# A change to a kernel

A Trainium2 kernel in raw Bass. Each change is traced through the code before it is run; then its result is given, and at the end why.

## The inputs

From the reference program:

~~~python
D_MODEL = 2048
BATCH = 1
SEQ = 256
DEPTH = 2
CHUNK = 64
Q_BLOCK = 128
N_MEM = 256
MAX_OFFSET = 4096
H_A = 4
DK_A = 64
DV_A = 2 * DK_A
H_B = 6
D_B = 128
FORGET_BIAS_CENTRE = 2.0
H_C = 6
Q_LORA = 512
KV_LORA = 256
D_NOPE = 64
D_ROPE = 32
DV_C = 128
ROPE_THETA = 10000.0
D_MIX = H_A * DV_A + H_B * D_B + H_C * DV_C
SPLIT_SIZES = (H_A * 2 * DK_A, H_A * 2 * DK_A, H_A * DV_A,
               H_B * D_B, H_B * D_B, H_B * D_B, H_B,
               Q_LORA, KV_LORA, D_ROPE)
D_IN = 2 * H_A * 2 * DK_A + H_A * DV_A + 3 * H_B * D_B + H_B + Q_LORA + KV_LORA + D_ROPE
N_BUCKETS = 32
MAX_DISTANCE = 512
H_X = 4
D_X = 128
D_FF = 4096
CONV_W = 3
EPS = 1e-6
NEG_INF = -1e30
kernel_name = "hymba_style_diff_fox_mla_streaming_trunk"
_drawn_inputs = setup_inputs
def setup_inputs(seed: int = 0) -> dict:
    key = jax.random.key(seed)
    ks = jax.random.split(key, 22)
    f32 = jnp.float32
    def nrm(k, shape, scale):
        return jax.random.normal(k, shape, f32) * scale
    def gain(k, shape):
        return 1.0 + 0.05 * jax.random.normal(k, shape, f32)
    x = nrm(ks[0], (BATCH, SEQ, D_MODEL), 1.0)
    mem = nrm(ks[1], (BATCH, N_MEM, D_MODEL), 1.0)
    offset = jax.random.randint(ks[2], (BATCH, 1), 0, MAX_OFFSET, dtype=jnp.int32)
    positions = offset + jnp.arange(SEQ, dtype=jnp.int32)[None, :]
    rel_bias = nrm(ks[3], (N_BUCKETS, H_A), 0.5)
    w_in = nrm(ks[4], (DEPTH, D_MODEL, D_IN), D_MODEL ** -0.5)
    b_forget = FORGET_BIAS_CENTRE + 0.5 * jax.random.normal(ks[5], (DEPTH, H_B), f32)
    lam = nrm(ks[6], (DEPTH, 4, DK_A), 0.1)
    q_norm = gain(ks[7], (DEPTH, Q_LORA))
    kv_norm = gain(ks[8], (DEPTH, KV_LORA))
    w_uq = nrm(ks[9], (DEPTH, Q_LORA, H_C * (D_NOPE + D_ROPE)), Q_LORA ** -0.5)
    w_ukv = nrm(ks[10], (DEPTH, KV_LORA, H_C * (D_NOPE + DV_C)), KV_LORA ** -0.5)
    head_norm = gain(ks[11], (DEPTH, D_MIX))
    w_out = nrm(ks[12], (DEPTH, D_MIX, D_MODEL), D_MIX ** -0.5)
    norm_gains = gain(ks[13], (DEPTH, 6, D_MODEL))
    mem_norm = gain(ks[14], (DEPTH, D_MODEL))
    wq_x = nrm(ks[15], (DEPTH, D_MODEL, H_X * D_X), D_MODEL ** -0.5)
    wkv_x = nrm(ks[16], (DEPTH, D_MODEL, 2 * H_X * D_X), D_MODEL ** -0.5)
    wo_x = nrm(ks[17], (DEPTH, H_X * D_X, D_MODEL), (H_X * D_X) ** -0.5)
    w_up = nrm(ks[18], (DEPTH, D_MODEL, 2 * D_FF), D_MODEL ** -0.5)
    conv_w = nrm(ks[19], (DEPTH, CONV_W, 2 * D_FF), CONV_W ** -0.5)
    conv_b = nrm(ks[20], (DEPTH, 2 * D_FF), 0.02)
    w_down = nrm(ks[21], (DEPTH, D_FF, D_MODEL), D_FF ** -0.5)
    return {"x": x, "mem": mem, "positions": positions, "rel_bias": rel_bias,
            "w_in": w_in, "b_forget": b_forget, "lam": lam, "q_norm": q_norm,
            "kv_norm": kv_norm, "w_uq": w_uq, "w_ukv": w_ukv, "head_norm": head_norm,
            "w_out": w_out, "norm_gains": norm_gains, "mem_norm": mem_norm,
            "wq_x": wq_x, "wkv_x": wkv_x, "wo_x": wo_x, "w_up": w_up,
            "conv_w": conv_w, "conv_b": conv_b, "w_down": w_down}
def setup_inputs(seed=0):
    import zlib
    import numpy as np
    out = dict(_drawn_inputs(seed))
    spreads = {}
    factors = {'conv_b': 2.82}
    for name, (base, spread) in spreads.items():
        noise = np.random.default_rng([zlib.crc32(name.encode()), seed]).standard_normal(out[name].shape)
        drawn = base * np.exp(spread * noise) if base else spread * noise
        out[name] = jnp.asarray(drawn.astype(out[name].dtype))
    for name, factor in factors.items():
        out[name] = (out[name] * factor).astype(out[name].dtype)
    return out
~~~

## The kernel

This version passes the check below. Parts that the changes do not touch are left out, as marked.

~~~python
from contextlib import ExitStack
import numpy as np
import concourse.bass as bass
from concourse import mybir
F32 = mybir.dt.float32
F32R = mybir.dt.float32r
BF16 = mybir.dt.bfloat16
I32 = mybir.dt.int32
ALU = mybir.AluOpType
ACT = mybir.ActivationFunctionType
AX = mybir.AxisListType.X
P = 128
D, SEQ, DEPTH = 2048, 256, 2
TB = SEQ // P
KC = D // P
H_A, DK_A, H_B, D_B, H_C = 4, 64, 6, 128, 6
Q_LORA, KV_LORA, D_NOPE, D_ROPE = 512, 256, 64, 32
D_FF, H_X, D_X, CHUNK = 4096, 4, 128, 64
DQ_C = D_NOPE + D_ROPE
EPS, NEG = 1e-6, -1e30
HEADS = H_A + H_B + H_C
HR = D_ROPE // 2
C_QA, C_KA, C_VA, C_QB, C_KB, C_VB = 0, 512, 1024, 1536, 2304, 3072
C_F, C_CQ, C_CKV = 3840, 3846, 4358
PW = 1024
RAW = 8
SPL = 4
W_IN_GROUPS = [
# ... lines 29 to 37 left out
N_IN = sum(g[2] for g in W_IN_GROUPS)
P_OUT = N_IN
P_MEMK = P_OUT + 32
P_WQ = P_MEMK + 8
P_MEMV = P_WQ + 8
P_WO = P_MEMV + 8
P_UP = P_WO + 8
UPG = 16
P_DOWN = P_UP + 8 * UPG
NPIECES = P_DOWN + 64
assert NPIECES % RAW == 0 and all(p % RAW == 0 for p in (P_OUT, P_MEMK, P_WQ, P_MEMV, P_WO, P_UP, P_DOWN))
G_OUT = len(W_IN_GROUPS)
G_MEMK, G_WQ, G_MEMV, G_WO, G_DOWN, NGROUPS = G_OUT + 4, G_OUT + 6, G_OUT + 8, G_OUT + 9, G_OUT + 13, G_OUT + 17
HEAD_ORDER = [10, 11, 12, 13, 14, 15, 4, 5, 6, 7, 8, 9, 0, 1, 2, 3]
OUT_HEAD = 6
OUT_ORDER = ([(0, j) for j in range(OUT_HEAD)] + [(1, j) for j in range(OUT_HEAD)]
# ... lines 54 to 56 left out
NCOL = CCONV + 16 * UPG
RBF, RINIT = 0, H_B
NROW = RINIT + 2
NEAR = [1, 2, 3, 4, 5, 6, 7, 8, 14, 23, 39, 64, 108, 182, 305]
EDGES = [-t + 1 for t in NEAR] + NEAR
EDGE_ROWS = 32
NEVER = -3.0e38
C_INV, C_EDGE, C_PLUS, C_MINUS, C_SEL, C_H1 = 0, D_ROPE // 2, D_ROPE // 2 + 1, D_ROPE // 2 + 5, D_ROPE // 2 + 9, D_ROPE // 2 + 25
C_FSGN = C_H1 + DEPTH * KC
C_FSUB, C_FLO, C_FA, C_FONE, C_FNEG, C_FPOS = [C_FSGN + 1 + i for i in range(5)] + [C_FSGN + 6 + H_B]
NCONST = C_FPOS + H_B
BIAS_ROUNDS = [(0, i, 4, P) for i in range(2)] + [(1, i, 2, SEQ) for i in range(4)]
RSQRT_BITS = float(0x5f3759df)
SQ_DB = float(np.float32(np.sqrt(D_B)))
HEAD_SEQ = [("C", h) for h in range(H_C)] + [("B", h) for h in range(H_B)] + [("A", h) for h in range(H_A)]
def jobs_of(n):
    return [(n, m) for m in range(2 if HEAD_SEQ[n][0] == "A" else 1)]
JOB = {}
# ... lines 75 to 77 left out
BATCHES = {H_A + H_B: (HEADS, H_C - 1), H_A: (H_A + H_B, H_C + H_B - 1), 0: (H_A, HEADS - 1)}
LAYER_TURN = [
# ... lines 80 to 91 left out
    ("x_rstd", 0), ("split", 8), ("split", 9)]
def layer_steps(layer):
    after = {}
    def at(p, *steps):
        after.setdefault(p, []).extend(steps)
# ... lines 97 to 188 left out
        steps.extend(sorted(after.get(p, []), key=lambda s: s[0] != "evac"))
# ... lines 190 to 208 left out
LAST_BY_TILE = 16 - SPL
H1_BEFORE = 4
LAYER_STEPS = [layer_steps(layer) for layer in range(DEPTH)]
STEPS = LAYER_STEPS[-1]
def piece_group(p):
    for gi, (_, _, n, _, _) in enumerate(W_IN_GROUPS):
        if p < n:
            return gi, p
        p -= n
def piece_width(p):
    if p >= N_IN:
        return PW
    gi, j = piece_group(p)
    _, kind, _, ch, w = W_IN_GROUPS[gi]
    return ch * w
BANKED = ("latent_T", "latent_qk_T", "head_T", "O", "T", "forget_scan", "R", "mem_T", "h1", "h1_0", "h1_1", "h2", "h3", "XS", "XT", "XO", "bias")
def bank_items():
    items = [(-1, ("h1", i)) for i in range(H1_BEFORE)]
    for layer in range(DEPTH):
        for s in LAYER_STEPS[layer]:
            if s[0] in BANKED:
                items.append((layer, s))
            elif s[0] == "S":
                items += [(layer, ("S", j)) for j in jobs_of(s[1])]
    return items
ITEM = {key: w for w, key in enumerate(bank_items())}
LAST_ITEMS = {(layer, b): max((w, key) for key, w in ITEM.items() if key[0] == layer and w % 4 == b)[1]
              for layer in range(DEPTH) for b in range(4)}
GROUP = {g[0]: i for i, g in enumerate(W_IN_GROUPS)}
GROUP_END = {}
# ... lines 239 to 250 left out
T_GROUPS = [i for i, g in enumerate(W_IN_GROUPS) if g[1] == "T"] + [G_MEMK, G_MEMK + 1, G_WQ, G_WQ + 1]
T_BEFORE = dict(zip(T_GROUPS, [None] + T_GROUPS))
LATENT_CHUNKS = [[0, 1], [2], [3], [4], [5]]
TSPLITTED = ("latent_T", "head_T", "mem_T", "h1", "h1_0", "h1_1", "h2", "h3", "XO")
TSPLIT = {key: n for n, key in enumerate(k for k in ITEM if k[1][0] in TSPLITTED)}
class Steps:
    def __init__(self, eng, sem):
        self.eng, self.sem, self.n = eng, sem, 0
    def done(self, ins):
        ins.then_inc(self.sem, 1)
        self.n += 1
        self.eng.wait_ge(self.sem, self.n)
def build(nc, stream, x_in, mem_in, pos_in, consts_in, cols_in, rows_in, lam_in, gains_in, out):
    with ExitStack() as ctx:
        def sem(name):
            return ctx.enter_context(nc.semaphore(name))
        base = (nc.sbuf_base + 31) // 32 * 32
        K = 1024
        def sb(name, shape, off, dt=F32):
            n = int(np.prod(shape[1:])) * (2 if dt == BF16 else 4)
            assert base + off + n <= nc.sbuf_usable_end, (name, off, n)
            return nc.alloc_sbuf_tensor_at(name, shape, dt, offset=base + off)
# ... lines 273 to 278 left out
        BIG = 112 * K
# ... lines 280 to 323 left out
        y_f = sb("y_f", [P, 8, TB, 256], 96 * K)
        SCR = 176 * K
# ... lines 326 to 340 left out
        def small(name, shape, dt=F32):
            t = sb(name, shape, off[0], dt)
            off[0] += (int(np.prod(shape[1:])) * 4 + 31) // 32 * 32
            return t
# ... lines 345 to 362 left out
        rtmp = small("rtmp", [P, 32])
        rst = small("rst", [P, 32])
        rst_x = small("rst_x", [P, TB])
        rst_m = small("rst_m", [P, TB])
# ... lines 367 to 381 left out
        ps = ctx.enter_context(nc.psum_tensor("ps", [P, 8, 512], F32))
# ... lines 383 to 387 left out
        split_free = sem("split_free")
# ... lines 389 to 396 left out
        mem_sq = sem("mem_sq")
        memv_first = sem("memv_first")
        vx_first = sem("vx_first")
        lat_sq = sem("lat_sq")
        rstx_ready = sem("rstx_ready")
        rstm_ready = sem("rstm_ready")
        y_sq = sem("y_sq")
        y_half = sem("y_half")
        down_first = sem("down_first")
        x_tile0 = sem("x_tile0")
        out_ready = sem("out_ready")
        gain_here = sem("gain_here")
        par_here = sem("par_here")
        mem_here = sem("mem_here")
        first_here = sem("first_here")
        setup_pool = sem("setup_pool")
        setup_dve = sem("setup_dve")
        setup_act = sem("setup_act")
        tab_ready = sem("tab_ready")
        rst_ready = sem("rst_ready")
        up_sum = sem("up_sum")
        up_tap = sem("up_tap")
        bias_done = sem("bias_done")
        lam_prod_ready = sem("lam_prod_ready")
        lam_exp_ready = sem("lam_exp_ready")
        c_scaled = sem("c_scaled")
        k_cat_ready = sem("k_cat_ready")
        f_abs = sem("f_abs")
        f_exp = sem("f_exp")
        f_one = sem("f_one")
        f_ln = sem("f_ln")
# ... lines 428 to 447 left out
        dve_step = sem("dve_step")
# ... lines 449 to 454 left out
        def acc_slot(l, g):
            return (l * NGROUPS + g) % 2
        def acc_read(l, g):
            return acc_free[acc_slot(l, g)], (l * NGROUPS + g) // 2 + 2
        def item_read(l, item):
            w = ITEM[(l, item)]
            return bank_free[w % 4], w // 4 + 2
        def item_done(l, item):
            return bank_done, ITEM[(l, item)] + 1
        def x_block(l, k, i):
            return x_ready, l * 24 + (8 + 8 * k + i + 1)
        def pieces_used(l, p):
            return split_free, l * NPIECES + (SPL + p)
        def score_tile_slot(n):
            return JOB[(n, 0)] % 3
        def acc(l, g, b):
            return ps[:, 2 * acc_slot(l, g) + b, :]
        def bank(l, item):
            return ps[:, 4 + ITEM[(l, item)] % 4, :]
        def tsplit_job(item, layer):
            kind, i = item
            two = [2 * i, 2 * i + 1]
            if kind in ("h1", "h1_0", "h1_1"):
                at = C_H1 + layer * KC
                return h_t, two, [consts[:, at + c:at + c + 1] for c in two]
            if kind == "h2":
# ... lines 481 to 491 left out
        bias_hbm0 = nc.dram_tensor("bias_hbm0", (4 * H_A, 4, 8 * P), F32, kind="Internal").ap()
        bias_hbm1 = nc.dram_tensor("bias_hbm1", (4 * H_A, 4, 8 * SEQ), F32, kind="Internal").ap()
        block = ctx.enter_context(nc.Block())
        @block.sync
        def _(sp):
            sp.dma_start(pos_i[:], pos_in).then_inc(first_here, 16)
            xs = x_in.rearrange("(t p) d -> p t d", p=P)
            for j in range(RAW):
                if j < 4:
                    cs = slice(512 * j, 512 * j + 512)
                    sp.dma_start(x[:, :, cs], xs[:, :, cs]).then_inc(x_here[j], 16)
                sp.dma_start(raw[:, j, :], stream[j]).then_inc(landed[j], 16)
            rounds = NPIECES // RAW
            narrow_rounds = 1 + max(p // RAW for p in range(N_IN) if piece_width(p) < PW)
            for l in range(DEPTH):
                for r in range(1 if l == 0 else l * rounds, l * rounds + narrow_rounds):
                    for j in range(RAW):
                        w = piece_width((r - l * rounds) * RAW + j)
                        sp.wait_ge(lo_ready, r * RAW + (j + 1 - RAW))
                        sp.dma_start(raw[:, j, 0:w], stream[r * RAW + j][:, 0:w]).then_inc(landed[j], 16)
                with sp.Fori(l * rounds + narrow_rounds, (l + 1) * rounds) as r:
                    for j in range(RAW):
                        sp.wait_ge(lo_ready, r * RAW + (j + 1 - RAW))
                        sp.dma_start(raw[:, j, :], stream[r * RAW + j]).then_inc(landed[j], 16)
            for tb in range(TB):
                for k in range(4):
                    sp.wait_ge(out_ready, 4 * tb + k + 1)
                    cs = slice(512 * k, 512 * k + 512)
                    sp.dma_start(out[tb * P:(tb + 1) * P, cs], x[:, tb, cs]).then_inc(stored, 16)
            sp.wait_ge(stored, 128)
        @block.tensor
        def _(pe):
            pe.sem_inc(split_free, SPL)
            def x_transposes(b, i):
                for kk in range(2):
                    for tb in range(TB):
                        mm = pe.transpose(b[:, kk * SEQ + tb * P:kk * SEQ + (tb + 1) * P],
                                          x[:, tb, (2 * i + kk) * P:(2 * i + kk + 1) * P], ident[:])
                mm.then_inc(bank_done, 1)
            pe.wait_ge(setup_pool, 1)
            for i in range(H1_BEFORE):
                pe.wait_ge(x_here[i // 2], 16)
                pe.wait_ge(bank_free[i % 4], i // 4 + 1)
                x_transposes(ps[:, 4 + i % 4, :], i)
            for l in range(DEPTH):
                def take_bank(item):
                    w = ITEM[(l, item)]
                    pe.wait_ge(bank_free[w % 4], w // 4 + 1)
                    return bank(l, item)
                def take_acc(g, later=0):
                    pe.wait_ge(acc_free[acc_slot(l, g)], later + ((l * NGROUPS + g) // 2 + 1))
                def take_piece(p):
                    pe.wait_ge(lo_ready, l * NPIECES + p + 1)
                def nat_mm(g, slot, c0, src, chunks, width, first, last, col=0, woff=0, tbs=range(TB)):
                    hi = w_hi[:, slot, woff:woff + len(chunks) * width].rearrange("p (c n) -> p c n", n=width)
                    lo = w_lo[:, slot, woff:woff + len(chunks) * width].rearrange("p (c n) -> p c n", n=width)
                    for j, c in enumerate(chunks):
                        f, e = first and j == 0, last and j == len(chunks) - 1
                        for tb in tbs:
                            dst = acc(l, g, tb)[:, col:col + width]
# ... lines 552 to 557 left out
                def t_mm(g, slot, src, chunks, first, last):
                    hi = w_hi[:, slot, :].rearrange("p (c n) -> p c n", n=256)
                    lo = w_lo[:, slot, :].rearrange("p (c n) -> p c n", n=256)
                    for j, c in enumerate(chunks):
                        f, e = first and j == 0, last and j == len(chunks) - 1
                        for nt in range(2):
                            pe.matmul(acc(l, g, nt), hi[:, j, nt * P:(nt + 1) * P], src[:, c, :, :],
                                      start=f, stop=False, skip_group_check=True)
                        for nt in range(2):
                            mm = pe.matmul(acc(l, g, nt)[:, SEQ:2 * SEQ], lo[:, j, nt * P:(nt + 1) * P], src[:, c, 0, :],
                                           start=False, stop=e, skip_group_check=True)
                    return mm
                def tile_ready(item):
                    pe.wait_ge(*item_read(l, item))
                def w_in_piece(p):
# ... lines 573 to 585 left out
                    else:
                        if gi == 0:
                            pe.wait_ge(*item_read(-1 if l == 0 and j < H1_BEFORE else l, ("h1", j)))
                        mm = nat_mm(gi, p % SPL, 0, h_t, [2 * j, 2 * j + 1], width, j == 0, j == n - 1)
                    mm.then_inc(split_free, 1)
# ... lines 591 to 607 left out
                def piece(p):
                    if p < P_OUT:
                        w_in_piece(p)
                    elif p < P_MEMK:
                        k, j = OUT_ORDER[p - P_OUT]
                        if j == 0:
                            take_acc(G_OUT + k)
                        take_piece(p)
                        tile_ready(("head_T", j))
                        nat_mm(G_OUT + k, p % SPL, 0, o_t, HEAD_ORDER[2 * j:2 * j + 2], 512, j == 0, j == 7).then_inc(split_free, 1)
                    elif p < P_MEMV:
                        k, j = (p - P_MEMK) // 4, (p - P_MEMK) % 4
                        src, tiles = (m_t, "mem_T") if k < 2 else (h2_t, "h2")
                        if j == 0:
                            take_acc(G_MEMK + k)
                        take_piece(p)
                        for t in range(2):
                            tile_ready((tiles, 2 * j + t))
                        t_mm(G_MEMK + k, p % SPL, src, range(4 * j, 4 * j + 4), j == 0, j == 3).then_inc(split_free, 1)
                    elif p < P_WO:
                        j = p - P_MEMV
                        if j == 0:
                            take_acc(G_MEMV)
                        take_piece(p)
                        if j < 7:
                            nat_mm(G_MEMV, p % SPL, 0, m_t, [2 * j, 2 * j + 1], 512, j == 0, False).then_inc(split_free, 1)
                        else:
                            nat_mm(G_MEMV, p % SPL, 0, m_t, [2 * j, 2 * j + 1], 512, False, True, tbs=(0,)).then_inc(memv_first, 1)
                            nat_mm(G_MEMV, p % SPL, 0, m_t, [2 * j, 2 * j + 1], 512, False, True, tbs=(1,)).then_inc(split_free, 1)
                    elif p < P_UP:
                        k, j = (p - P_WO) // 2, (p - P_WO) % 2
                        if j == 0:
                            take_acc(G_WO + k)
                        take_piece(p)
                        tile_ready(("XO", 2 * j + 1))
                        nat_mm(G_WO + k, p % SPL, 0, xo_t, [2 * j, 2 * j + 1], 512, j == 0, j == 1).then_inc(split_free, 1)
                    else:
                        j = p - P_UP
                        if j == 0:
                            for g in (G_WO + 2, G_WO + 3):
                                pe.wait_ge(*acc_read(l, g))
                            pe.wait_ge(up_free[0], l * (UPG // 2) + 1)
                        tile_ready(("h3", j))
                        up_piece(0, j, p)
                def down_tile(g, p, j, tb):
                    take_piece(p)
                    mm = nat_mm(g, p % SPL, 0, act_t, [2 * j, 2 * j + 1], 512, False, j == 15, tbs=(tb,))
                    if tb == 1:
                        mm.then_inc(split_free, 1)
                    elif j == 15:
                        mm.then_inc(down_first, 1)
                def x_tile(step):
                    kind, i = step
                    if kind == "h1" and l == 0:
                        pe.wait_ge(x_here[i // 2], 16)
                        pe.wait_ge(x_ready, 8)
                    elif kind == "h1":
                        pe.wait_ge(*x_block(l - 1, 2, i))
                    else:
                        pe.wait_ge(*x_block(l, {"h2": 0, "h3": 1}[kind], i))
                    x_transposes(take_bank(step), i)
# ... lines 669 to 868 left out
        def _(act):
            def split_hi(slot, rslot, landed_count, piece_count, width=PW):
                act.wait_ge(landed[rslot], landed_count)
                act.wait_ge(split_free, piece_count)
                act.activation(w_hi[:, slot, 0:width], raw[:, rslot, 0:width], ACT.Copy).then_inc(hi_ready, 1)
            act.dma_start(consts[:], consts_in).then_inc(first_here, 16)
            def hi_tile(dst, chunks, gains, b):
                for kk, c in enumerate(chunks):
                    kw = {} if gains is None else {"scale": gains[kk]}
                    ins = act.activation(dst[:, c, 0, :], b[:, kk * SEQ:(kk + 1) * SEQ], ACT.Copy, **kw)
                ins.then_inc(tsplit_hi, 1)
            def hi_half(dst, chunks, gains, b, tb):
                for kk, c in enumerate(chunks):
                    ins = act.activation(dst[:, c, 0, tb * P:(tb + 1) * P], b[:, kk * P:(kk + 1) * P], ACT.Copy, scale=gains[kk])
                ins.then_inc(tsplit_hi, 1)
# ... lines 884 to 891 left out
            for l in range(DEPTH):
                def split(p):
                    w = piece_width(p % NPIECES)
                    split_hi(p % SPL, p % RAW, (l * (NPIECES // RAW) + p // RAW + 1) * 16, l * NPIECES + p + 1, w)
                def split_dyn(p0, j, i, per):
                    q = p0 + j
                    split_hi(q % SPL, q % RAW, (l * (NPIECES // RAW) + i * (per // RAW) + (q // RAW + 1)) * 16,
                             l * NPIECES + i * per + (q + 1))
                def read_bank(item):
                    act.wait_ge(*item_done(l, item))
                    return bank(l, item)
                def free_bank(ins, item):
                    ins.then_inc(bank_free[ITEM[(l, item)] % 4], 1)
                def tsplit(item):
                    b = read_bank(item)
                    if item[0] in ("h1_0", "h1_1"):
                        hi_half(*tsplit_job(item, l), b, int(item[0][3]))
                    else:
                        hi_tile(*tsplit_job(item, l), b)
                def group_done(g, dyn=0):
                    act.wait_ge(*pieces_used(l, dyn + GROUP_END[g]))
                def x_stats(k, half):
                    act.wait_ge(x_ready, l * 24 + (4 + 4 * half + 8 * k))
                    if half == 1:
                        act.wait_ge(x_sq, l * 6 + (2 * k + 1))
                    for tb in range(TB):
                        ins = act.activation(junk[:, 1024 * tb:1024 * tb + 1024], x[:, tb, 1024 * half:1024 * half + 1024],
                                             ACT.Square, accum_out=xsq[:, tb, half:half + 1])
                    ins.then_inc(x_sq, 1)
                def t_evac_lo(g):
                    group_done(g)
                    if T_BEFORE[g] is not None:
                        act.wait_ge(*acc_read(l, T_BEFORE[g]))
                    act.activation(t_lo[:], ps[:, 2 * acc_slot(l, g):2 * acc_slot(l, g) + 2, SEQ:2 * SEQ], ACT.Copy).then_inc(t_lo_ready, 1)
                def y_squares(g, yk):
                    group_done(g)
                    if yk > 0:
                        act.wait_ge(y_sq, l * 24 + 2 * yk)
                    for tb in range(TB):
                        if tb == 1:
                            act.wait_ge(y_half, l * 11 + yk + 1)
                        act.activation(junk[:, 512 * tb:512 * tb + 512], acc(l, g, tb), ACT.Square,
                                       accum_out=ysq[:, tb, yk % 4:yk % 4 + 1]).then_inc(y_sq, 1)
                def y_square(layer, tb):
                    if tb == 0:
                        act.wait_ge(down_first, layer + 1)
                    else:
                        act.wait_ge(*pieces_used(layer, NPIECES))
                    act.wait_ge(y_sq, layer * 24 + 22)
                    act.activation(junk[:, 512 * tb:512 * tb + 512], acc(layer, G_DOWN + 3, tb), ACT.Square,
                                   accum_out=ysq[:, tb, 3:4]).then_inc(y_sq, 1)
                def load_params():
                    act.wait_ge(x_ready, l * 24 + 8)
                    act.dma_start(cols[:], cols_in[l]).then_inc(par_here, 16)
                    act.dma_start(rows[:], rows_in[l].partition_broadcast(P)).then_inc(par_here, 16)
                    act.dma_start(lam_row[:], lam_in[l].partition_broadcast(P)).then_inc(par_here, 16)
                if l == 0:
                    load_params()
                for step in LAYER_STEPS[l]:
# ... lines 951 to 957 left out
                    elif kind == "evac":
# ... lines 959 to 965 left out
                        if gi == G_MEMV:
                            act.wait_ge(rstm_ready, l + 1)
                            act.wait_ge(memv_first, l + 1)
                            act.activation(vx[:, 0, :], acc(l, gi, 0), ACT.Copy, scale=rst_m[:, 0:1]).then_inc(vx_first, 1)
                            group_done(gi)
                            act.activation(vx[:, 1, :], acc(l, gi, 1), ACT.Copy, scale=rst_m[:, 1:2]).then_inc(acc_free[acc_slot(l, gi)], 1)
                            continue
                        if gi >= G_MEMK:
# ... lines 974 to 1009 left out
                    elif kind == "bias":
                        i = step[1]
                        b = read_bank(step)
                        dst = bias_raw0[:, i, :] if i < 2 else bias_raw1[:, i - 2, :]
                        act.activation(dst, b, ACT.Copy).then_inc(bias_out, 1)
                        act.wait_ge(bias_out, i + 1)
                        act.sem_inc(bank_free[ITEM[(l, step)] % 4], 1)
# ... lines 1017 to 1066 left out
                    elif kind == "mem_stats":
                        tb = step[1]
                        act.wait_ge(mem_here, l * 16 + 16)
                        act.wait_ge(y_sq, l * 24 + 4)
                        if tb == 1:
                            act.wait_ge(mem_sq, l * 2 + 1)
# ... lines 1073 to 1085 left out
                    elif kind == "latent_qk_T":
# ... lines 1087 to 1090 left out
                        act.activation(qc_t[0:DQ_C, h, :], b[0:DQ_C, 0:SEQ], ACT.Copy)
                        free_bank(act.activation(kc_t[0:DQ_C, h, :], b[0:DQ_C, SEQ:2 * SEQ], ACT.Copy), step)
                    elif step == ("forget", "exp"):
                        act.wait_ge(f_abs, l + 1)
                        act.activation(e_f[:], e_f[:], ACT.Exp, scale=-1.0).then_inc(f_exp, 1)
                    elif step == ("forget", "ln"):
                        act.wait_ge(f_one, l + 1)
# ... lines 1098 to 1106 left out
                    elif kind == "T":
                        n = step[1]
                        b = read_bank(step)
                        if n >= 1:
                            act.wait_ge(*item_done(l, ("O", n - 1)))
                        free_bank(act.activation(p_t[:], b[:, 0:384], ACT.Copy), step)
                def up_split(i, half, j):
                    split_dyn(P_UP + 8 * half + SPL, j, i, 16)
                def up_tail(i, half, j):
                    g = i * 2 + half
                    if j == 0:
                        act.wait_ge(*pieces_used(l, i * 16 + (P_UP + 8 * half + 8)))
                        act.wait_ge(up_free[1 - half], l * (UPG // 2) + i + (1 + half))
                        act.activation(up_lo[:], ps[:, 4 * half:4 * half + 4, SEQ:2 * SEQ], ACT.Copy).then_inc(up_lo_ready, 1)
                    if j == 3:
                        act.wait_ge(up_conv_ready, l * UPG + g + 1)
                        act.activation(up_g[:], up_c[:, 0:2, :], ACT.Gelu_apprx_tanh).then_inc(up_gelu_ready, 1)
                    if j == 5:
                        act.wait_ge(up_mul_ready, l * UPG + g + 2)
                        act.activation(act_t[:, bass.ds(2 * g, 2), 0, :], up_a[:], ACT.Copy).then_inc(up_hi_ready, 1)
                with act.Fori(0, UPG // 2 - 1) as i:
                    for j in range(8):
# ... lines 1129 to 1136 left out
                for j in range(8):
                    split(P_DOWN + SPL + j)
                    up_tail(UPG // 2 - 1, 1, j)
                act.wait_ge(act_ready, l * UPG + UPG)
                act.dma_start(gain_f[:], gains_in[l * 3 + 2].partition_broadcast(P)).then_inc(gain_here, 16)
                for j in range(8, 16):
                    split(P_DOWN + SPL + j)
                for k in range(1, 4):
                    y_squares(G_DOWN + k - 1, 8 + k - 1)
                    for j in range(16):
                        if P_DOWN + 16 * k + SPL + j < NPIECES + (2 if l < DEPTH - 1 else 0):
                            split(P_DOWN + 16 * k + SPL + j)
                if l == DEPTH - 1:
                    for tb in range(TB):
                        y_square(l, tb)
        @block.vector
        def _(dve):
            st = Steps(dve, dve_step)
            def split_lo(slot, rslot, count, width=PW):
                dve.wait_ge(hi_ready, count)
                dve.tensor_tensor(w_lo[:, slot, 0:width], raw[:, rslot, 0:width],
                                  w_hi[:, slot, 0:width].bitcast(F32), ALU.subtract).then_inc(lo_ready, 1)
            dve.sem_inc(up_mul_ready, 1)
            for s in range(2):
                dve.sem_inc(acc_free[s], 1)
                dve.sem_inc(up_free[s], 1)
            for b in range(4):
                dve.sem_inc(bank_free[b], 1)
            dve.wait_ge(first_here, 32)
            dve.tensor_copy(posq_keep[:], pos_i[:, SEQ:SEQ + TB])
            st.done(dve.tensor_copy(pos[:], pos_i[:]))
# ... lines 1168 to 1177 left out
            def lo_tile(dst, chunks, gains, b):
                for kk, c in enumerate(chunks):
                    src, hi = b[:, kk * SEQ:(kk + 1) * SEQ], dst[:, c, 0, :].bitcast(F32)
                    if gains is None:
                        ins = dve.tensor_tensor(dst[:, c, 1, :], src, hi, ALU.subtract)
                    else:
                        ins = dve.scalar_tensor_tensor(dst[:, c, 1, :], src, gains[kk], hi, ALU.mult, ALU.subtract)
                return ins
            def lo_half(dst, chunks, gains, b, tb):
                for kk, c in enumerate(chunks):
                    q = slice(tb * P, (tb + 1) * P)
                    ins = dve.scalar_tensor_tensor(dst[:, c, 1, q], b[:, kk * P:(kk + 1) * P], gains[kk],
                                                   dst[:, c, 0, q].bitcast(F32), ALU.mult, ALU.subtract)
                return ins
            for i in range(H1_BEFORE):
                dve.wait_ge(tsplit_hi, i + 1)
                lo_tile(*tsplit_job(("h1", i), 0), ps[:, 4 + i % 4, :]).then_inc(bank_free[i % 4], 1)
                if i < SPL:
                    split_lo(i, i, i + 1, piece_width(i))
            dve.sem_inc(x_ready, 8)
            inv2pi, magic = float(np.float32(0.5 / np.pi)), 12582912.0
            c1 = 6.28125
            c2 = float(np.float32(np.round((2 * np.pi - c1) * 2 ** 21) / 2 ** 21))
            c3 = float(np.float32(2 * np.pi - c1 - c2))
            def angles():
                for tb in range(TB):
                    ins = dve.tensor_scalar(ang[:, tb, :], inv, posq_keep[:, tb:tb + 1], None, ALU.mult)
                st.done(ins)
            def turn(a, quarter):
                t = trig[:, a]
                st.done(dve.tensor_scalar(t, ang[:], inv2pi, quarter, ALU.mult, ALU.add))
                st.done(dve.tensor_scalar(t, t, magic, None, ALU.add))
                st.done(dve.tensor_scalar(t, t, magic, None, ALU.subtract))
                r = kr[:, :, 0:HR]
                st.done(dve.scalar_tensor_tensor(r, t, -c1, ang[:], ALU.mult, ALU.add))
                st.done(dve.scalar_tensor_tensor(r, t, -c2, r, ALU.mult, ALU.add))
                st.done(dve.scalar_tensor_tensor(r, t, -c3, r, ALU.mult, ALU.add))
                st.done(dve.tensor_scalar(r, r, float(quarter * 2 * np.pi), None, ALU.add))
                st.done(dve.tensor_scalar(t, r, 3.1415925, -3.1415925, ALU.min, ALU.max))
# ... lines 1217 to 1236 left out
            for l in range(DEPTH):
                def split(p):
                    split_lo(p % SPL, p % RAW, l * NPIECES + p + 1, piece_width(p % NPIECES))
                def split_dyn(p0, j, i, per):
                    q = p0 + j
                    split_lo(q % SPL, q % RAW, l * NPIECES + i * per + (q + 1))
                def read_bank(item):
                    dve.wait_ge(*item_done(l, item))
                    return bank(l, item)
                def free_bank(ins, item):
                    ins.then_inc(bank_free[ITEM[(l, item)] % 4], 1)
                def tsplit(item):
                    dve.wait_ge(tsplit_hi, TSPLIT[(l, item)] + 1)
                    if item[0] in ("h1_0", "h1_1"):
                        free_bank(lo_half(*tsplit_job(item, l), bank(l, item), int(item[0][3])), item)
                    else:
                        free_bank(lo_tile(*tsplit_job(item, l), bank(l, item)), item)
                def t_evac(g, dst, factors):
                    dve.wait_ge(t_lo_ready, l * len(T_GROUPS) + T_GROUPS.index(g) + 1)
                    st.done(dve.tensor_tensor(dst, ps[:, 2 * acc_slot(l, g):2 * acc_slot(l, g) + 2, 0:SEQ], t_lo[:], ALU.add))
                    dve.tensor_tensor(dst, dst, factors[:].unsqueeze(1).to_broadcast([P, 2, SEQ]), ALU.mult).then_inc(
                        acc_free[acc_slot(l, g)], 1)
                def y_gain(g, yk, yt, gt):
                    k = yk % 4
                    dve.wait_ge(gain_here, l * 48 + 16 * (yk // 4 + 1))
                    dve.wait_ge(*pieces_used(l, GROUP_END[g]))
                    for tb in (1, 0):
                        if tb == 0:
                            dve.wait_ge(y_sq, l * 24 + 2 * yk + 1)
                        ins = dve.tensor_tensor(yt[:, 2 * k:2 * k + 2, tb, :],
                                                acc(l, g, tb).rearrange("p (b n) -> p b n", n=256),
# ... lines 1268 to 1270 left out
                    st.done(ins)
                    dve.wait_ge(y_sq, l * 24 + 2 * yk + 2)
                    dve.sem_inc(acc_free[acc_slot(l, g)], 1)
                def y_rstd():
                    st.done(dve.tensor_reduce(ysum[:], ysq[:], AX, ALU.add))
                    rsqrt(rst[:, 0:TB], 0, TB, [(ysum[:], D, TB)])
                def y_part(layer):
                    dve.wait_ge(y_sq, layer * 24 + 22)
                    st.done(dve.tensor_reduce(ypart[:, :, 0:1], ysq[:, :, 0:3], AX, ALU.add))
                    dve.tensor_scalar(ypart[:, :, 1:2], ypart[:, :, 0:1], 1.0 / D, EPS, ALU.mult, ALU.add)
                    st.done(dve.tensor_scalar(ypart[:, :, 2:3], ypart[:, :, 0:1], -0.5 / D, -0.5 * EPS, ALU.mult, ALU.add))
                def y_root(layer, tb):
                    c = slice(tb, tb + 1)
                    dve.wait_ge(y_sq, layer * 24 + 23 + tb)
                    dve.tensor_scalar(var[:, c], ysq[:, tb, 3:4], 1.0 / D, ypart[:, tb, 1:2], ALU.mult, ALU.add)
                    st.done(dve.tensor_scalar(nvar[:, c], ysq[:, tb, 3:4], -0.5 / D, ypart[:, tb, 2:3], ALU.mult, ALU.add))
                    st.done(dve.tensor_scalar(rst[:, c].bitcast(I32), var[:, c].bitcast(I32), -0.5, RSQRT_BITS, ALU.mult, ALU.add))
                    for _ in range(3):
                        st.done(dve.tensor_scalar(rtmp[:, c], rst[:, c], rst[:, c], nvar[:, c], ALU.mult, ALU.mult))
                        st.done(dve.scalar_tensor_tensor(rst[:, c], rtmp[:, c], 1.5, rst[:, c], ALU.add, ALU.mult))
                def y_last(layer, tb):
                    dve.wait_ge(y_sq, layer * 24 + 23 + tb)
                    st.done(dve.tensor_tensor(y_f[:, 6:8, tb, :], acc(layer, G_DOWN + 3, tb).rearrange("p (b n) -> p b n", n=256),
                                              gain_f[:, 1536:2048].rearrange("p (b n) -> p b n", n=256), ALU.mult))
                def upd_tile(tb, i):
                    c = slice(256 * i, 256 * i + 256)
                    dve.scalar_tensor_tensor(x[:, tb, c], y_f[:, i, tb, :], rst[:, tb:tb + 1], x[:, tb, c],
                                             ALU.mult, ALU.add).then_inc(x_tile0 if tb == 0 else x_ready, 1)
                def x_update(yt, i):
                    for tb in range(TB):
                        c = slice(256 * i, 256 * i + 256)
                        ins = dve.scalar_tensor_tensor(x[:, tb, c], yt[:, i, tb, :], rst[:, tb:tb + 1], x[:, tb, c],
                                                       ALU.mult, ALU.add)
                    ins.then_inc(x_ready, 1)
                for step in LAYER_STEPS[l]:
                    kind = step[0]
                    if kind in ("split", "lo"):
# ... lines 1308 to 1310 left out
                    elif kind == "y_root":
                        y_root(l - 1, step[1])
                    elif kind == "y_last":
                        for tb in range(TB):
                            y_last(l - 1, tb)
                        dve.sem_inc(acc_free[acc_slot(l - 1, G_DOWN + 3)], 1)
                    elif kind == "upd_tile":
                        upd_tile(*step[1:])
# ... lines 1319 to 1510 left out
                    elif kind == "onorm":
# ... lines 1512 to 1519 left out
                        rsqrt(rst[:, 0:TB * nh], 0, TB * nh, [(ssq[:, 0:TB * nh], P, TB * nh)])
                        st.done(dve.tensor_tensor(v, rst[:, 0:TB * nh].rearrange("p (t h) -> p t h", t=TB), r, ALU.mult))
                        if h0 == 0:
                            st.done(dve.tensor_scalar(v, v, rows[:, RINIT + 1:RINIT + 2], None, ALU.mult))
# ... lines 1524 to 1527 left out
                dve.wait_ge(*item_read(l, ("R", "h3")))
                dve.sem_inc(gate, 1)
                def up_split(i, half, j):
                    split_dyn(P_UP + 8 * half + SPL, j, i, 16)
# ... lines 1532 to 1565 left out
                    up_split(UPG // 2 - 1, 1, j)
                    up_tail(UPG // 2 - 1, 0, j)
                for j in range(8):
                    split(P_DOWN + SPL + j)
                    up_tail(UPG // 2 - 1, 1, j)
                for j in range(8, 16):
                    split(P_DOWN + SPL + j)
                for k in range(1, 4):
                    y_gain(G_DOWN + k - 1, 8 + k - 1, y_f, gain_f)
                    for j in range(16):
                        if P_DOWN + 16 * k + SPL + j < NPIECES + (2 if l < DEPTH - 1 else 0):
                            split(P_DOWN + 16 * k + SPL + j)
                if l == DEPTH - 1:
                    y_part(l)
                    for tb in range(TB):
                        y_root(l, tb)
                        y_last(l, tb)
                        for k in range(4):
                            xs = x[:, tb, 512 * k:512 * k + 512].rearrange("p (b n) -> p b n", n=256)
                            dve.scalar_tensor_tensor(xs, y_f[:, 2 * k:2 * k + 2, tb, :], rst[:, tb:tb + 1], xs,
                                                     ALU.mult, ALU.add).then_inc(out_ready, 1)
        @block.gpsimd
        def _(pool):
            pool.memset(ident[:], 0.0)
            pool.memset(z_w[:], 0.0)
            pool.memset(mask_b[:], 0.0)
            pool.memset(mask_c[:], 0.0).then_inc(pool_step, 1)
            pool.wait_ge(pool_step, 1)
            pool.affine_select(out=ident[:], in_=ident[:], compare_op=ALU.not_equal, fill=1.0, base=0,
                               pattern=[[-1, P]], channel_multiplier=1).then_inc(setup_pool, 1)
            pool.affine_select(out=mask_b[:, 0:P], in_=mask_b[:, 0:P], compare_op=ALU.is_ge, fill=NEG, base=0,
                               pattern=[[-1, P]], channel_multiplier=1).then_inc(pool_step, 1)
            pool.affine_select(out=mask_b[:, P:384], in_=mask_b[:, P:384], compare_op=ALU.is_ge, fill=NEG, base=P,
                               pattern=[[-1, SEQ]], channel_multiplier=1).then_inc(pool_step, 1)
            pool.memset(mask_c[0:CHUNK, CHUNK:P], NEG).then_inc(pool_step, 1)
            pool.memset(mask_c[0:CHUNK, 384 - CHUNK:384], NEG).then_inc(pool_step, 1)
            pool.wait_ge(pool_step, 5)
            pool.sem_inc(setup_pool, 1)
            pool.wait_ge(bias_out, 2)
            for s in range(4):
                pool.dma_start(bias_hbm0[:, s, :], bias_raw0[32 * s:32 * s + 4 * H_A].rearrange("p i n -> p (i n)")).then_inc(bias_put, 16)
            pool.wait_ge(bias_out, 6)
            for s in range(4):
                pool.dma_start(bias_hbm1[:, s, :], bias_raw1[32 * s:32 * s + 4 * H_A].rearrange("p i n -> p (i n)")).then_inc(bias_put, 16)
            pool.wait_ge(bias_put, 128)
            for g in range(4):
                q = slice(32 * g, 32 * g + 32)
                pool.dma_start(bias[q, :, 0:P], bias_hbm0[4 * g:4 * g + 4].rearrange("h s (x k) -> (s x) h k", k=P)).then_inc(bias_got, 16)
                pool.dma_start(bias[q, :, P:384], bias_hbm1[4 * g:4 * g + 4].rearrange("h s (x k) -> (s x) h k", k=SEQ)).then_inc(bias_got, 16)
            pool.wait_ge(bias_got, 128)
            pool.memset(bias[0:CHUNK, :, CHUNK:P], NEG).then_inc(pool_step, 1)
            pool.memset(bias[0:CHUNK, :, 384 - CHUNK:384], NEG).then_inc(pool_step, 1)
            pool.wait_ge(pool_step, 7)
            pool.sem_inc(bias_done, 1)
            for l in range(DEPTH):
                pool.wait_ge(par_here, l * 48 + 48)
                pool.sem_inc(gate, 1)
                with pool.Fori(0, UPG // 2) as i:
                    for half in range(2):
                        g = i * 2 + half
                        pool.wait_ge(up_mul_ready, l * UPG + g + 1)
                        pool.tensor_copy(cw[:], cols[:, bass.ds(g * 16 + CCONV, 16)]).then_inc(cw_ready, 1)
                        pool.wait_ge(cw_ready, l * UPG + g + 1)
                        pool.wait_ge(up_free[half], l * (UPG // 2) + i + 2)
                        pool.sem_inc(gate, 1)
                        for nt in range(4):
                            ins = pool.tensor_scalar(up_c[:, nt, :], up_u[:, nt, :], cw[:, 4 * nt + 2:4 * nt + 3],
                                                     cw[:, 4 * nt + 3:4 * nt + 4], ALU.mult, ALU.add)
                        ins.then_inc(up_aff_ready, 1)
def _stream(w):
    def piece(rows_cols, chunks):
        n = rows_cols.shape[1]
        a = rows_cols.reshape(chunks, P, n).transpose(1, 0, 2).reshape(P, chunks * n)
        if a.shape[1] < PW:
            a = np.concatenate([a, np.zeros((P, PW - a.shape[1]), a.dtype)], axis=1)
        return a
    out = np.zeros((DEPTH * NPIECES, P, PW), np.float32)
    n = 0
    def put(mat, chunks):
        nonlocal n
        rows_ = chunks * P
        for k in range(mat.shape[0] // rows_):
            out[n] = piece(mat[k * rows_:(k + 1) * rows_], chunks)
            n += 1
    for l in range(DEPTH):
        w_in, uq, ukv = w["w_in"][l], w["w_uq"][l], w["w_ukv"][l]
        f = w_in[:, C_F:C_F + H_B]
        cols_ = {"cq": w_in[:, C_CQ:C_CQ + Q_LORA], "ckv": w_in[:, C_CKV:C_CKV + KV_LORA + D_ROPE],
                 "va": w_in[:, C_VA:C_VA + 512], "vb": w_in[:, C_VB:C_VB + 512],
                 "vbf": np.concatenate([w_in[:, C_VB + 512:C_VB + 768], f], axis=1)}
        for name, kind, _, chunks, _ in W_IN_GROUPS:
            if kind == "T":
                c0 = {"qa": C_QA, "ka": C_KA, "qb": C_QB, "kb": C_KB}[name[:2]] + 256 * int(name[2])
                put(w_in[:, c0:c0 + 256], chunks)
            elif name.startswith("uq"):
                put(uq[:, 288 * int(name[2]):288 * int(name[2]) + 288], chunks)
            elif name.startswith("ukv"):
                put(ukv[:, 384 * int(name[3]):384 * int(name[3]) + 384], chunks)
            else:
                put(cols_[name], chunks)
        w_out = w["w_out"][l].reshape(KC, P, D)[HEAD_ORDER].reshape(D, D)
        for k, j in OUT_ORDER:
            put(w_out[256 * j:256 * j + 256, 512 * k:512 * k + 512], 2)
        for k in range(2):
            put(w["wkv_x"][l][:, 256 * k:256 * k + 256], 4)
        for k in range(2):
            put(w["wq_x"][l][:, 256 * k:256 * k + 256], 4)
        put(w["wkv_x"][l][:, 512:1024], 2)
        for k in range(4):
            put(w["wo_x"][l][:, 512 * k:512 * k + 512], 2)
        up = w["w_up"][l].reshape(D, 2, UPG, 256)
        for g in range(UPG):
            put(up[:, :, g].reshape(D, 512), 2)
        for k in range(4):
            put(w["w_down"][l][:, 512 * k:512 * k + 512], 2)
    assert n == DEPTH * NPIECES
    return out
def kernel(**inputs):
    import concourse.bacc as bacc
    from concourse.bass_utils import run_bass_kernel_spmd
    w = {k: np.ascontiguousarray(v) for k, v in inputs.items()}
    cols = np.zeros((DEPTH, P, NCOL), np.float32)
    rows = np.zeros((DEPTH, NROW), np.float32)
    gains = np.zeros((DEPTH * 3, D), np.float32)
    consts = np.zeros((P, NCONST), np.float32)
    for l in range(DEPTH):
        def column(v):
            return v.reshape(-1, P).T
# ... lines 1694 to 1741 left out
    args = [nc.dram_tensor(n, a.shape, mybir.dt.from_np(a.dtype), kind="ExternalInput").ap() for n, a in arrays.items()]
    out = nc.dram_tensor("out", (SEQ, D), F32, kind="ExternalOutput").ap()
# ... lines 1744 to 1747 left out
~~~

## The check

Each version is built for the chip and then run in the instruction-level simulator with its race detector on. The run must end, and the outputs must be finite and agree with the reference within bounds. A version can fail by a data race, a semaphore race, a deadlock, NaN or inf, wrong values, a read of memory that it has not written, or a refusal by the build. The simulator fills memory that was never written with NaN and refuses most reads of bytes that still belong to an earlier tile.

## Change 1, to the kernel above

~~~diff
--- before.py
+++ after.py
@@ -409,6 +409,9 @@
         par_here = sem("par_here")
         mem_here = sem("mem_here")
         first_here = sem("first_here")
+        out_pool = sem("out_pool")
+        root_ready = sem("root_ready")
+        share_ready = sem("share_ready")
         setup_pool = sem("setup_pool")
         setup_dve = sem("setup_dve")
         setup_act = sem("setup_act")
@@ -514,8 +517,11 @@
                         sp.wait_ge(lo_ready, r * RAW + (j + 1 - RAW))
                         sp.dma_start(raw[:, j, :], stream[r * RAW + j]).then_inc(landed[j], 16)
             for tb in range(TB):
-                for k in range(4):
-                    sp.wait_ge(out_ready, 4 * tb + k + 1)
+                for k in (1, 0, 2, 3):
+                    if k == 0:
+                        sp.wait_ge(out_pool, tb + 1)
+                    else:
+                        sp.wait_ge(out_ready, 3 * tb + k)
                     cs = slice(512 * k, 512 * k + 512)
                     sp.dma_start(out[tb * P:(tb + 1) * P, cs], x[:, tb, cs]).then_inc(stored, 16)
             sp.wait_ge(stored, 128)
@@ -1149,6 +1155,8 @@
                 if l == DEPTH - 1:
                     for tb in range(TB):
                         y_square(l, tb)
+                        act.wait_ge(root_ready, tb + 1)
+                        act.activation(y_f[:, 0:2, tb, :], y_f[:, 0:2, tb, :], ACT.Copy, scale=rst[:, tb:tb + 1]).then_inc(share_ready, 1)
         @block.vector
         def _(dve):
             st = Steps(dve, dve_step)
@@ -1289,7 +1297,10 @@
                         st.done(dve.tensor_scalar(rtmp[:, c], rst[:, c], rst[:, c], nvar[:, c], ALU.mult, ALU.mult))
                         st.done(dve.scalar_tensor_tensor(rst[:, c], rtmp[:, c], 1.5, rst[:, c], ALU.add, ALU.mult))
                 def y_last(layer, tb):
-                    dve.wait_ge(y_sq, layer * 24 + 23 + tb)
+                    if tb == 1 and layer == DEPTH - 1:
+                        dve.wait_ge(*pieces_used(layer, NPIECES))
+                    else:
+                        dve.wait_ge(y_sq, layer * 24 + 23 + tb)
                     st.done(dve.tensor_tensor(y_f[:, 6:8, tb, :], acc(layer, G_DOWN + 3, tb).rearrange("p (b n) -> p b n", n=256),
                                               gain_f[:, 1536:2048].rearrange("p (b n) -> p b n", n=256), ALU.mult))
                 def upd_tile(tb, i):
@@ -1578,9 +1589,13 @@
                 if l == DEPTH - 1:
                     y_part(l)
                     for tb in range(TB):
+                        if tb == 1:
+                            y_last(l, tb)
                         y_root(l, tb)
-                        y_last(l, tb)
-                        for k in range(4):
+                        dve.sem_inc(root_ready, 1)
+                        if tb == 0:
+                            y_last(l, tb)
+                        for k in range(1, 4):
                             xs = x[:, tb, 512 * k:512 * k + 512].rearrange("p (b n) -> p b n", n=256)
                             dve.scalar_tensor_tensor(xs, y_f[:, 2 * k:2 * k + 2, tb, :], rst[:, tb:tb + 1], xs,
                                                      ALU.mult, ALU.add).then_inc(out_ready, 1)
@@ -1632,6 +1647,10 @@
                             ins = pool.tensor_scalar(up_c[:, nt, :], up_u[:, nt, :], cw[:, 4 * nt + 2:4 * nt + 3],
                                                      cw[:, 4 * nt + 3:4 * nt + 4], ALU.mult, ALU.add)
                         ins.then_inc(up_aff_ready, 1)
+            for tb in range(TB):
+                pool.wait_ge(share_ready, tb + 1)
+                xs = x[:, tb, 0:512].rearrange("p (b n) -> p b n", n=256)
+                pool.tensor_tensor(xs, xs, y_f[:, 0:2, tb, :], ALU.add).then_inc(out_pool, 1)
 def _stream(w):
     def piece(rows_cols, chunks):
         n = rows_cols.shape[1]
~~~

### Trace

1. The diff, in order.
 - Three semaphores are added: `out_pool`, `root_ready`, `share_ready`.
 - The sync queue stores the blocks in order k = 1, 0, 2, 3. Block 0 waits on `out_pool`, the others on `out_ready` at `3 * tb + k`.
 - ScalarE, last layer: after each `y_square(l, tb)` it waits for `root_ready`, scales `y_f[:, 0:2, tb, :]` in place by `rst[:, tb:tb + 1]` and increments `share_ready`.
 - `y_last`: for tb = 1 in the last layer the wait is `pieces_used(layer, NPIECES)` instead of `y_sq`. It touches PSUM `acc(layer, G_DOWN + 3, 1)`.
 - VectorE tail: `y_last(l, 1)` moves before `y_root(l, 1)`, `root_ready` is incremented after each root, and the x update covers k = 1..3 only.
 - GpSimd tail: after `share_ready`, it adds `y_f[:, 0:2, tb, :]` into `x[:, tb, 0:512]` and increments `out_pool`.

2. Store counts. VectorE emits three `out_ready` increments per tb, for k = 1, 2, 3. For tb = 0 the sync queue waits for 1, then `out_pool` 1, then 2 and 3. For tb = 1 it waits for 4, `out_pool` 2, then 5 and 6. The increments sit on the updates in VectorE order, so value 3·tb + k means that block k of tile tb was written. Eight stores of 16 make 128, the value in `sp.wait_ge(stored, 128)`. The counts agree.

3. Could the handshakes deadlock? The order is:
 - ScalarE: `y_square(l, 0)` brings `y_sq` to 24 + 23 = 47, then it waits for `root_ready` 1.
 - VectorE: `y_root(l, 0)` waits for 24 + 23 + 0 = 47, computes, and increments `root_ready` to 1.
 - ScalarE then scales, and goes on to `y_square(l, 1)`, which waits for all pieces and for 46, and brings `y_sq` to 48.
 - VectorE: `y_last(l, 1)` waits only for pieces; `y_root(l, 1)` waits for 48, then increments `root_ready` to 2.
 - ScalarE scales tile 1 and GpSimd adds it.
 No wait in this chain depends on something behind itself. PE supplies the pieces without any of the new semaphores, since `split` on both engines comes before this tail.

4. Is `rst` complete when `root_ready` rises? `dve.sem_inc(root_ready, 1)` is an increment separate from the computing instruction, and the Trainium skill's PSUM page warns that a separate sequencer increment says nothing about completion. Here the last write of `rst[:, c]` is inside `st.done(...)`, whose `self.eng.wait_ge(self.sem, self.n)` holds the queue until that write has completed. The increment follows it. The root of tile 1 writes column 1 and ScalarE's scale of tile 0 reads column 0, so the bytes differ.

5. The in-place scale of `y_f[:, 0:2, tb, :]`. Its writer is `y_gain(G_DOWN, 8, y_f, gain_f)` with k = 0, columns `2 * k:2 * k + 2` = 0:2, closed by `st.done(ins)` after the loop. The VectorE tail now starts at k = 1, so its reads are 2:4, 4:6 and 6:8, and `y_last` writes 6:8. ScalarE is the sole user of 0:2 until `share_ready`, which is on the activation itself. Both operands are in SBUF, and the [P, 1] scale is an ordinary ScalarE operand.

6. GpSimd's update of `x[:, tb, 0:512]`. The last earlier writers are the VectorE updates counted by `x_ready`; `x_stats` on ScalarE waits for counts of `x_ready` for each round of this layer's updates, and `root_ready` also comes later in VectorE's order, after waits on VectorE completions. The chain VectorE, ScalarE, GpSimd therefore covers them. VectorE's concurrent final updates begin at column 512. Elements of one GpSimd instruction stay within each partition, and all operands are SBUF. The store waits for `out_pool`, attached to the add. The value is x + y·rst, equal up to rounding to the removed fused form.

7. The changed PSUM wait needs the actual banks. `NGROUPS = G_OUT + 17` and `G_DOWN + 3 = G_OUT + 16`. For l = 1, `acc_slot` is (G_OUT + 17 + G_OUT + 16) % 2 = (2·G_OUT + 33) % 2 = 1. So `acc(1, G_DOWN + 3, 0)` is bank 2 and `acc(1, G_DOWN + 3, 1)` is bank 3.
 Bank 2: ScalarE reads it in `y_square(l, 0)`, reaching 47; VectorE reads it in `y_last(l, 0)` after `y_sq` 47. That pair is ordered.

8. Bank 3: what separates its two readers?
 - ScalarE: `act.wait_ge(*pieces_used(layer, NPIECES))`, `act.wait_ge(y_sq, layer * 24 + 22)`, then `ACT.Square` over `acc(layer, G_DOWN + 3, tb)`.
 - VectorE: `dve.wait_ge(*pieces_used(layer, NPIECES))`, then `tensor_tensor` with the same bank as input.
 Both wait for `split_free` = 2·NPIECES + SPL. The `y_sq` 46 wait was met long before. The latest VectorE event that ScalarE has observed is `root_ready` = 1, which precedes `y_last(l, 0)`, the updates, and `y_last(l, 1)`. The latest ScalarE event that VectorE has observed is `y_sq` = 47, which precedes `y_square(l, 1)`. So neither read is ordered before the other, in either direction.

9. Could they avoid each other in practice? After `root_ready` 1, ScalarE has one scale of 512 elements and then the square; VectorE has `y_last(l, 0)` and three 512-element updates. Their timing may or may not overlap, but no semaphore decides it. If the last pieces are late, both engines can be released by the same `split_free` increment.

10. Does reading against reading matter? The Trainium skill's PSUM page says that two engines accessing one bank and quadrant at once raise a collision, ScalarE-read with VectorE-read included, and readers can get wrong data. Both accesses here span all 128 partitions of bank 3. The printed code guards the same pattern: `y_squares` waits on `y_half` before its tb = 1 read, and `y_gain` waits for `y_sq` before its tb = 0 read. The replaced wait for 48 was this guard in the tail. For layer 0, `y_last` still takes the `else` branch, so only the final tail is exposed.

11. Parts of `y_gain` and `kernel` are left out; nothing in them can order step 8, since both instruction tails are printed in full from `root_ready` on.

12. Weighing: stores, roots, the ScalarE share and the GpSimd add all close, with no cycle and no uninitialised read. The one fault is the unordered pair of reads of PSUM bank 3 by ScalarE and VectorE. The forecast is that the race detector reports a PSUM bank conflict in the last layer's tile 1.

Verdict before the run: it fails with a data race (chance of passing: 9 in 100).

### Result

The version failed with a data race.

~~~text
PsumBankConflict: PSUM bank conflict (core 0): Activation READ(ps) and the earlier DVE READ(ps) both use PSUM bank 3, partitions 0-31, and nothing orders them: the earlier instruction is DVE instruction #2139 and engine Activation is only synchronized with DVE instructions through #2134.
Prior Instruction I-15698 : DVE TensorTensor wait:S[split_free]>=692 out=[dt.float32@y_f_98_set+3328:[[4096, 128], [512, 2], [1, 256]]] in=[dt.float32@ps_set+1536:[[4096, 128], [1, 512]], dt.float32@gain_f_97_set+1536:[[2048, 128], [1, 512]]] op=AluOpType.mult  update:S[dve_step]++1
Current Instruction I-12377 : ACT Activation wait:S[y_sq]>=46 out=[dt.bfloat16@junk_105_set+512:[[2048, 128], [1, 512]], dt.float32@ysq_136_set+7:[[8, 128], [1, 1]]] in=[dt.float32@ps_set+1536:[[4096, 128], [1, 512]], 0, 1, 0] func=ActivationFunctionType.Square  update:S[y_sq]++1
~~~

## Trying a fix

Step 8 found it: `y_last(l, 1)`, released by `split_free` 692, and `y_square(l, 1)`, waiting for `y_sq` 46, read bank 3 unordered. A completion signal from `y_last` to ScalarE orders them and keeps the early product that restoring `y_sq` 48 would delay.

~~~diff
--- before.py
+++ after.py
@@ -413,4 +413,5 @@
         root_ready = sem("root_ready")
         share_ready = sem("share_ready")
+        last_read = sem("last_read")
         setup_pool = sem("setup_pool")
         setup_dve = sem("setup_dve")
@@ -1155,4 +1156,6 @@
                 if l == DEPTH - 1:
                     for tb in range(TB):
+                        if tb == 1:
+                            act.wait_ge(last_read, 1)
                         y_square(l, tb)
                         act.wait_ge(root_ready, tb + 1)
@@ -1592,4 +1595,5 @@
                         if tb == 1:
                             y_last(l, tb)
+                            dve.sem_inc(last_read, 1)
                         y_root(l, tb)
                         dve.sem_inc(root_ready, 1)
~~~

`st.done` inside `y_last` waits for its PSUM read, so `last_read` rises only afterwards and ScalarE's square follows. No cycle arises: that product needs the last pieces and tile 0's root, while `y_sq` 48 is awaited only after the signal. One semaphore is added and no old count moves. The remaining risk is a second fault in the ScalarE scale or GpSimd add; their printed handshakes look closed. Chance of passing: 91 in 100.

The patched version passed the check.

The run confirms that `last_read` orders the two reads and that its wait causes no deadlock; the patched version was not run on a chip. It cures the fault: ScalarE's tile 1 square starts only after VectorE's product has completed. Given up is the overlap of that square with `y_last(l, 0)`, the three tile 0 updates and `y_last(l, 1)`. The wait for `y_sq` 48 in `y_last` is the other place to mend.

## Why change 1 failed

The Trainium skill's PSUM page measures a ScalarE read against a VectorE read on one bank and quadrant as a collision, after which the readers mostly get wrong data. A chip meets it when the two reads overlap; whether they do in this tail was not tried on a chip. Before the change, `y_root(l, 1)` and then `y_last(l, 1)` both waited for the count that the square itself raises, so VectorE's read came after ScalarE's.

The trace in hindsight. The forecast before the first run was right. Step 8 decided it, with step 7 giving the bank and step 10 the read-against-read rule; all three hold. Step 5 rested partly on the left-out lines of `y_gain`, and step 6 on `x_stats` steps in the left-out schedule. The result settles the doubt of step 9: the checker objects to the missing order, whatever the timing. The patched version keeps the ScalarE share, the GpSimd add, the store order and the early `y_last(l, 1)`, and the check found no fault in them.

To carry over. When a PSUM read is moved earlier or its wait is replaced by the producer's semaphore, list every other engine that reads or writes the same bank on the same 32-partition quadrant, and check that semaphores still separate the two accesses, in one direction or the other. A wait on the other reader's count may be the only bank guard, even though no data flows between them.
